# A change to a kernel

A Trainium2 kernel in Tile for eight cores. Each change is traced through the code before it is run; then its result is given, and at the end why.

## The inputs

From the reference program:

~~~python
D_MODEL = 1024
BATCH = 1
SEQ = 256
DEPTH = 1
MEM_LEN = 256
GDN_HEADS = 4
GDN_DK = 128
GDN_DV = 128
GDN_CONV = 4
GDN_CHUNK = 64
SB_HEADS = 8
SB_DH = 64
SB_QBLOCK = 128
MEM_HEADS = 4
MEM_DH = 128
N_BRANCHES = 3
N_EXPERTS = 32
TOP_K = 4
D_FF = D_MODEL
SWIGLU_LIMIT = 7.0
SWIGLU_ALPHA = 1.702
MOE_BLOCK = 128
LN_EPS = 1e-5
NORM_EPS = 1e-6
DEEPNORM_ALPHA = (2 * DEPTH) ** 0.25
DEEPNORM_BETA = (8 * DEPTH) ** -0.25
GDN_QK = GDN_HEADS * GDN_DK
GDN_V = GDN_HEADS * GDN_DV
SB_W = SB_HEADS * SB_DH
MEM_W = MEM_HEADS * MEM_DH
GDN_CONV_CH = 2 * GDN_QK + GDN_V
IN_SIZES = (GDN_QK, GDN_QK, GDN_V, GDN_V, GDN_HEADS, GDN_HEADS, SB_W, SB_W, SB_W, MEM_W, N_BRANCHES * D_MODEL)
D_IN = sum(IN_SIZES)
kernel_name = 'hybrid_gdn_stickbreak_memxattn_moe_deepnorm'
_drawn_inputs = setup_float32
def setup_float32(seed: int = 0) -> dict:
    key = jax.random.key(0)
    ks = jax.random.split(key, 24)
    f32 = jnp.float32
    nrm = lambda k, shape, scale: jax.random.normal(k, shape, f32) * scale
    dt = jnp.exp(jax.random.uniform(ks[5], (DEPTH, GDN_HEADS), f32, np.log(1e-3), np.log(1e-1)))
    return {
        'x': nrm(ks[0], (BATCH, SEQ, D_MODEL), 1.0),
        'mem': nrm(ks[1], (BATCH, MEM_LEN, D_MODEL), 1.0),
        'w_in': nrm(ks[2], (DEPTH, D_MODEL, D_IN), D_MODEL ** -0.5),
        'w_conv': nrm(ks[3], (DEPTH, GDN_CONV, GDN_CONV_CH), GDN_CONV ** -0.5),
        'a_log': jnp.log(jax.random.uniform(ks[4], (DEPTH, GDN_HEADS), f32, 1.0, 16.0)),
        'dt_bias': dt + jnp.log(-jnp.expm1(-dt)),
        'gdn_norm_w': 1.0 + nrm(ks[6], (DEPTH, GDN_DV), 0.01),
        'w_mem_kv': nrm(ks[7], (DEPTH, D_MODEL, 2 * MEM_W), D_MODEL ** -0.5),
        'w_p_gdn': nrm(ks[8], (DEPTH, GDN_V, D_MODEL), GDN_V ** -0.5),
        'w_p_sb': nrm(ks[9], (DEPTH, SB_W, D_MODEL), SB_W ** -0.5),
        'w_p_mem': nrm(ks[10], (DEPTH, MEM_W, D_MODEL), MEM_W ** -0.5),
        'w_o': nrm(ks[11], (DEPTH, D_MODEL, D_MODEL), D_MODEL ** -0.5 * DEEPNORM_BETA),
        'ln1_g': 1.0 + nrm(ks[12], (DEPTH, D_MODEL), 0.01),
        'ln1_b': nrm(ks[13], (DEPTH, D_MODEL), 0.01),
        'w_router': nrm(ks[14], (DEPTH, D_MODEL, N_EXPERTS), D_MODEL ** -0.5),
        'b_router': nrm(ks[15], (DEPTH, N_EXPERTS), 0.01),
        'w_gate_up': nrm(ks[16], (DEPTH, N_EXPERTS, D_MODEL, 2 * D_FF), D_MODEL ** -0.5),
        'b_gate_up': nrm(ks[17], (DEPTH, N_EXPERTS, 2 * D_FF), 0.01),
        'w_down': nrm(ks[18], (DEPTH, N_EXPERTS, D_FF, D_MODEL), D_FF ** -0.5 * DEEPNORM_BETA),
        'b_down': nrm(ks[19], (DEPTH, N_EXPERTS, D_MODEL), 0.01),
        'ln2_g': 1.0 + nrm(ks[20], (DEPTH, D_MODEL), 0.01),
        'ln2_b': nrm(ks[21], (DEPTH, D_MODEL), 0.01),
    }
def setup_float32(seed=0):
    import zlib
    import numpy as np
    out = dict(_drawn_inputs(seed))
    spreads = {}
    factors = {'gdn_norm_w': 31.833,
     'ln1_g': 9.48,
     'ln1_b': 17.524,
     'b_router': 37.821,
     'b_gate_up': 21.418,
     'b_down': 41.865,
     'ln2_g': 200.0,
     'ln2_b': 191.577,
     'mem': 3.528,
     'w_mem_kv': 3.499,
     'w_p_mem': 3.706}
    for name, (base, spread) in spreads.items():
        noise = np.random.default_rng([zlib.crc32(name.encode()), seed]).standard_normal(out[name].shape)
        drawn = base * np.exp(spread * noise) if base else spread * noise
        out[name] = jnp.asarray(drawn.astype(out[name].dtype))
    for name, factor in factors.items():
        out[name] = (out[name] * factor).astype(out[name].dtype)
    return out
def setup_inputs():
    return {k: jnp.asarray(v).astype(jnp.bfloat16) for k, v in setup_float32(0).items()}
~~~

## The kernel

This version passes the check below. Parts that the changes do not touch are left out, as marked.

~~~python
import numpy as np
import concourse.bass as bass
from concourse import mybir
BF = mybir.dt.bfloat16
F32 = mybir.dt.float32
ACT = mybir.ActivationFunctionType
ALU = mybir.AluOpType
AX = mybir.AxisListType
C = 64
ALPHA = 2.0 ** 0.25
GROUPS = [list(range(8))]
class _Arena:
    def __init__(self, pool, start, size):
        self.pool, self.at, self.end = pool, start, start + size
        self.tags = {}
    def tile(self, shape, dtype, name, tag=None, bufs=1):
        n = 2 if dtype == BF else 4
        for d in shape[1:]:
            n *= d
        n = (n + 31) // 32 * 32
        if tag in self.tags:
            return self.pool.tile(shape, dtype, name=name, tag=tag, bufs=bufs, offset=self.tags[tag])
        if tag:
            self.tags[tag] = self.at
        t = self.pool.tile(shape, dtype, name=name, tag=tag or name, bufs=bufs, offset=self.at)
        self.at += n * bufs
        assert self.at <= self.end, (name, self.at, self.end)
        return t
KB = 1024
B_SIZE, M_SIZE = 38 * KB, 44 * KB
GU0 = B_SIZE
D0 = GU0 + 32 * KB
GU1 = D0 + 16 * KB
D1 = GU1 + 32 * KB
# ... lines 35 to 49 left out
def _tables():
# ... lines 51 to 58 left out
    cb = np.concatenate([blk, q4, z], axis=1).astype(ml_dtypes.bfloat16)
    hs = np.zeros((4, 8, 256), np.float32)
    for h in range(4):
# ... lines 62 to 68 stand in the diff
    V, S, P, T, D = nc.vector, nc.scalar, nc.gpsimd, nc.tensor, nc.sync
    x, mem, w_in = ins["x"], ins["mem"], ins["w_in"]
    cb_np, hs_np, fl_np = _tables()
    cb_d = nc.inline_tensor(cb_np, name="cbt")
    hs_d = nc.inline_tensor(hs_np, name="hst")
    fl_d = nc.inline_tensor(fl_np, name="flt")
    pid = nc.partition_id()
    hd = pid // 2
    half = pid % 2
    with tc.sbuf_pool(name="all", bufs=1) as pool:
        pb = _Arena(pool, 0, B_SIZE)
        commG = pb.tile([128, 8, 128], BF, name="commG")
        commM = pb.tile([128, 8, 128], BF, name="commM")
        commS = pb.tile([64, 8, 256], BF, name="commS")
# ... lines 83 to 92 stand in the diff
    V, S, P, T, D = engs
    cb_d, hs_d, fl_d = tabs
    pid, hd, half = ids
    commG, commM, commS, commX, commR, commL, commA, commO = comms
    x, mem, w_in = ins["x"], ins["mem"], ins["w_in"]
    mm = T.matmul
    act_last, act_set = [], [None]
    def use_set(name):
        ld = S.preload_act_table_set(name)
        for i in act_last:
            tc.add_manual_dep(ld.ins, i.ins.name, mybir.DependencyInfo(mybir.DependencyClass.NoSync, mybir.DependencyReason.DATA),
                              reason="table order")
        act_last.clear()
        act_set[0] = ld
    def act_f(*a, **k):
        i = S.activation(*a, **k)
        if act_set[0] is not None:
            tc.add_manual_dep(i.ins, act_set[0].ins.name,
                              mybir.DependencyInfo(mybir.DependencyClass.NoSync, mybir.DependencyReason.DATA),
                              reason="table order")
        act_last.append(i)
        return i
    ident = pb.tile([128, 128], BF, name="ident")
# ... lines 116 to 120 left out
    cb = pb.tile([128, 512], BF, name="cb")
    blkf = pb.tile([128, 128], F32, name="blkf")
    P.memset(onesb[:], 1.0)
    P.affine_select(out=ident[:], in_=onesb[:], pattern=[[1, 128]], compare_op=ALU.is_equal, fill=0.0,
                    base=0, channel_multiplier=-1)
    P.memset(mstrict[:], 1.0)
    for b in (0, 2):
        P.affine_select(out=mstrict[:, b, :], in_=onesb[:], pattern=[[1, 128]], compare_op=ALU.is_gt, fill=0.0,
                        base=0, channel_multiplier=-1)
# ... lines 130 to 136 stand in the diff
    gcol = pb.tile([128, 8, 2], F32, name="gcol")
    srow = pb.tile([128, 32], F32, name="srow")
    crow = pb.tile([128, 32], F32, name="crow")
    gu_t, dn_t = [], []
    dma_chain = []
    def chained(inst):
        if len(dma_chain) >= 4:
            tc.add_manual_dep(inst.ins, dma_chain[-4].ins.name,
                              mybir.DependencyInfo(mybir.DependencyClass.Sync, mybir.DependencyReason.DATA),
                              reason="pace weight loads")
# ... lines 147 to 166 stand in the diff
    with tc.psum_pool(name="ps1", bufs=1) as pp:
        def ps(dt=F32, tag="s", bufs=2):
            n = 512 if dt == F32 else 1024
            return pp.tile([128, n], dt, tag=tag, name="ps_" + tag, bufs=bufs)
        gcnt = [0]
        def psg(dt=F32):
            gcnt[0] += 1
            return ps(dt, f"g{gcnt[0] % 2}", 2)
        def psm(dt=F32):
            return ps(dt, "m", 2)
        xn = pe1.tile([128, 2, 1024], BF, name="xn")
        mn = pe1.tile([128, 2, 1024], BF, name="mn")
        wg4 = pe1.tile([128, 4, 8, 128], BF, name="wg4")
        wab = p1.tile([128, 8, 8], BF, name="wab")
        wsb = pe1.tile([128, 3, 8, 64], BF, name="wsb")
        wmq = pe1.tile([128, 8, 128], BF, name="wmq")
        wkv = pe1.tile([128, 2, 8, 128], BF, name="wkv")
        wgt = pe1.tile([128, 3, 8, 128], BF, name="wgt")
        hs = p1.tile([8, 256], F32, name="hs")
# ... lines 186 to 209 stand in the diff
        wo = p1.tile([128, 8, 128], BF, name="wo")
        xs = p1.tile([128, 2, 128], BF, name="xs")
        wr = p1.tile([128, 8, 32], BF, name="wr")
        wro = p1.tile([128, 32], BF, name="wro")
# ... lines 214 to 238 stand in the diff
        mincl = p1.tile([128, 3, 128], BF, name="mincl")
        tri = p1.tile([128, 128], BF, name="tri")
        ii2 = p1.tile([128, 2, 2, 128], BF, name="ii2")
        ones1 = p1.tile([128, 256], F32, name="ones1")
        P.memset(mincl[:], 1.0)
        for b in (0, 2):
            P.affine_select(out=mincl[:, b, :], in_=onesb[:], pattern=[[1, 128]], compare_op=ALU.is_ge, fill=0.0,
                            base=0, channel_multiplier=-1)
        P.affine_select(out=tri[:], in_=onesb[:], pattern=[[-1, 128]], compare_op=ALU.is_gt, fill=0.0,
                        base=0, channel_multiplier=1)
# ... lines 249 to 251 left out
        for l in range(7):
            n = 1 << l
            view = lev[:, l, :].rearrange("p (b s c) -> p b s c", s=2, c=n)[:, :, 1, :]
            P.affine_select(out=view, in_=neg[:].rearrange("p (b c) -> p b c", c=n),
                            pattern=[[-2 * n, 64 // n], [0, n]], compare_op=ALU.is_ge, fill=0.0, base=0, channel_multiplier=1)
            P.affine_select(out=view, in_=view, pattern=[[2 * n, 64 // n], [0, n]], compare_op=ALU.is_ge, fill=0.0,
                            base=n - 1, channel_multiplier=-1)
        for a in range(2):
            for b in range(2):
# ... lines 261 to 301 stand in the diff
            act_f(out[:], out[:], ACT.Exp, scale=-1.0)
            act_f(out[:], out[:], ACT.Ln, bias=1.0)
            act_f(out[:], out[:], ACT.Exp, scale=-1.0)
        pab = psg()
        proj(pab[0:8, 0:256], wab)
        abr = p1.tile([8, 256], F32, name="abr")
        S.copy(abr[:], pab[0:8, 0:256])
        pa = psg()
        mm(pa[:, 0:256], lhsT=hs[:, 0:128], rhs=abr[:], start=True, stop=True)
# ... lines 311 to 333 left out
        P.tensor_tensor(mb[:, 0:2].rearrange("p a b -> p (a b)"), mstrict[:, 0:2].rearrange("p a b -> p (a b)"), beta[:], ALU.mult)
        P.tensor_tensor(mb[:, 2], mstrict[:, 2], beta[:, 128:256], ALU.mult)
        et = p1.tile([128, 3, 128], F32, name="et")
        V.tensor_scalar(et[:, 0:2].rearrange("p a b -> p (a b)"), gc[:], colv[:, 0:1], 0.0, ALU.subtract, ALU.max)
        V.tensor_scalar(et[:, 2], gc[:, 128:256], colv[:, 1:2], 0.0, ALU.subtract, ALU.max)
        act_f(et[:], et[:], ACT.Exp, scale=nea[:])
# ... lines 340 to 345 stand in the diff
        pn = psg()
        mm(pn[:], lhsT=onesb[:], rhs=sq[:], start=True, stop=True)
        rn = p1.tile([128, 512], F32, name="rn")
        act_f(rn[:], pn[:], ACT.Ln, bias=eps[:, 0:1])
        act_f(rn[:], rn[:], ACT.Exp, scale=-0.5)
        kq = p1.tile([128, 2, 256], BF, name="kq")
        V.tensor_tensor(kq[:, 0], sil[1][:], rn[:, 0:256], ALU.mult)
        P.tensor_tensor(kq[:, 1], sil[0][:], rn[:, 256:512], ALU.mult)
        pk0, pk1 = psg(), psg()
# ... lines 355 to 360 left out
        sc = 128.0 ** -0.5
# ... lines 362 to 425 left out
        mine = bass.ds(half * 128, 128)
        osq = p1.tile([128, 128], BF, name="osq")
        act_f(osq[:], po[:, mine], ACT.Square)
        yz = p1.tile([128, 128], F32, name="yz")
        V.tensor_tensor(yz[:], po[:, mine], zw[:, mine], ALU.mult)
        pno = psg()
        mm(pno[:, 0:128], lhsT=onesb[:], rhs=osq[:], start=True, stop=True)
        ro = p1.tile([128, 128], F32, name="ro")
        act_f(ro[:], pno[:, 0:128], ACT.Ln, bias=eps[:, 1:2], scale=1.0 / 128)
# ... lines 435 to 486 stand in the diff
        proj(p_[0:64, 0:256], wsb[:, 0])
        S.mul(sqT[:], p_[0:64, 0:256], 0.125)
        p_ = ps()
        proj(p_[0:64, 0:256], wsb[:, 1])
        S.copy(skT[:], p_[0:64, 0:256])
        p_ = ps()
        for t in range(2):
            for k in range(8):
                mm(p_[:, t * 64:(t + 1) * 64], lhsT=xT[:, k, t * 128:(t + 1) * 128], rhs=wsb[:, 2, k, :],
# ... lines 496 to 518 left out
        act_f(zz[:], zz[:], ACT.Exp)
        wT = p1.tile([128, 384], BF, name="wT")
        P.tensor_tensor(wT[:], zz[:], msf, ALU.mult)
        pys = ps()
        mm(pys[0:64, 0:128], lhsT=sv[:, 0], rhs=wT[:, 0:128], start=True, stop=True)
        mm(pys[0:64, 128:256], lhsT=sv[:, 0], rhs=wT[:, 128:256], start=True, stop=False)
# ... lines 525 to 530 stand in the diff
        for buf, snd, i in ((commM, sendM, 0), (commS, sendS, 1), (commG, sendG, 2)):
            inc = cc.remote_dma_broadcast_einops(buf[:], snd[:], remote_sem=sems[i], repeat="R p f -> S p R f")
            cc.wait_inc(sems[i], inc, acquire=[buf[:]])
        acc = p1.tile([128, 256], F32, name="acc")
        acc2 = p1.tile([128, 256], F32, name="acc2")
        pM = ps()
        for h in range(4):
            mm(pM[:, 0:256], lhsT=wpm[:, h], rhs=commM[:, 2 * h:2 * h + 2, :].rearrange("p a b -> p (a b)"), start=(h == 0), stop=(h == 3))
        V.scalar_tensor_tensor(acc[:], thg[2][:], 1.0, pM[:, 0:256], ALU.mult, ALU.mult)
# ... lines 540 to 551 left out
        inc = cc.remote_dma_broadcast_einops(commX[:], sendX[:], remote_sem=sems[3], repeat="R p f -> S p R f")
        cc.wait_inc(sems[3], inc, acquire=[commX[:]])
# ... lines 554 to 600 left out
        inc = cc.remote_dma_broadcast_einops(commL[:], sendL[:], remote_sem=sems[4], repeat="R p t f -> S p R t f")
        cc.wait_inc(sems[4], inc, acquire=[commL[:]])
        inc = cc.remote_dma_broadcast_einops(commR[:], sendR[:], remote_sem=sems[5], repeat="R p f -> S p R f")
        cc.wait_inc(sems[5], inc, acquire=[commR[:]])
    with tc.psum_pool(name="psa", bufs=1, reuse_waits="tile") as pa_, tc.psum_pool(name="ps2", bufs=4, reuse_waits="tile") as pp:
        def ps(dt=F32):
            n = 512 if dt == F32 else 1024
            return pp.tile([128, n], dt, tag="ps", name="ps")
# ... lines 609 to 613 left out
        rstd = p2.tile([128, 2], F32, name="rstd")
# ... lines 615 to 620 left out
        lg = p2.tile([128, 2, 32], F32, name="lg")
        top = p2.tile([128, 2, 8], F32, name="top")
        Gm = p2.tile([128, 2, 4], BF, name="Gm")
        nmr = p2.tile([128, 2], F32, name="nmr")
        for t in range(2):
            V.scalar_tensor_tensor(lg[:, t], srow[:], nmu[:, t:t + 1], lr[:, t], ALU.mult, ALU.add)
        V.tensor_tensor(nmr[:], nmu[:], rstd[:], ALU.mult)
        for t in range(2):
            V.scalar_tensor_tensor(lg[:, t], lg[:, t], rstd[:, t:t + 1], crow[:], ALU.mult, ALU.add)
        for t in range(2):
            V.max(top[:, t], lg[:, t])
# ... lines 632 to 640 stand in the diff
        mm(pos[:, 4:8], lhsT=onesb[:], rhs=Gm[:, 0], start=False, stop=True)
        pof = p2.tile([128, 2, 4], F32, name="pof")
        V.scalar_tensor_tensor(pof[:].rearrange("p t e -> p (t e)"), Gm[:].rearrange("p t e -> p (t e)"), -1000.0, pos[:, 0:8],
                               ALU.mult, ALU.add)
        io = p2.tile([128, C], F32, name="io")
# ... lines 646 to 682 stand in the diff
            V.reciprocal(gs[:], gs[:])
            for t in range(2):
                V.tensor_scalar(Gb[:, t], G[:, t, bass.ds(pid * 4, 4)], gs[:, t:t + 1], None, ALU.mult)
            for e in range(4):
                V.scalar_tensor_tensor(Sg[:, :, e, :], Sm[:, e], 0.5, Gb[:, :, e].unsqueeze(2).to_broadcast([128, 2, C]), ALU.mult, ALU.mult)
            for i in range(2):
                pt = ps(BF)
                for t in range(2):
                    T.transpose(pt[:, t * 128:(t + 1) * 128], Sg[:, t, 2 * i:2 * i + 2, :].rearrange("p e c -> p (e c)"), ident[:])
                S.copy(SgT[i][:], pt[:, 0:256])
            pt = ps(BF)
            for t in range(2):
# ... lines 695 to 719 stand in the diff
        ye = None
        for e in range(4):
            gu, dn = gu_t[e], dn_t[e]
            act = acts[e // 2]
            for f2 in range(4):
                ph = ps()
                gl_ = p2.tile([128, 2 * C], F32, tag="glu", name="glu", bufs=2)
                li = p2.tile([128, 2 * C], F32, tag="lin", name="lin", bufs=2)
                for g in range(2):
                    for j in range(2):
                        o = ph[:, (g * 2 + j) * C:(g * 2 + j + 1) * C]
                        for k in range(8):
                            mm(o, lhsT=gu[f2][:, g, k, j * 128:(j + 1) * 128], rhs=xg[e][:, k], start=(k == 0), stop=(k == 7))
                        r = e * 16 + g * 8 + f2 * 2 + j
                        V.tensor_scalar((li if g else gl_)[:, j * C:(j + 1) * C], o, bcol[:, r:r + 1], 8.0 if g else 7.0, ALU.add, ALU.min)
                th = p2.tile([128, 2 * C], F32, tag="tha", name="tha", bufs=2)
                act_f(th[:], gl_[:], ACT.Tanh, scale=0.851)
                V.scalar_tensor_tensor(li[:], li[:], -6.0, gl_[:], ALU.max, ALU.mult)
                V.scalar_tensor_tensor(act[:, 2 * f2:2 * f2 + 2, (e % 2) * C:(e % 2 + 1) * C], th[:].rearrange("p (j c) -> p j c", j=2), 1.0,
# ... lines 739 to 791 stand in the diff
        V.bn_stats(st2[:], pf[:, 0:256])
        V.bn_aggr(ss[:], st2[:])
        V.scalar_tensor_tensor(ss[:, 1:2], ss[:, 0:1], ss[:, 0:1], ss[:, 1:2], ALU.mult, ALU.add)
        pst = ps()
        mm(pst[:, 0:2], lhsT=blkf[:], rhs=ss[:], start=True, stop=True)
# ... lines 797 to 800 left out
        act_f(var[:], var[:], ACT.Ln, bias=eps[:, 2:3], scale=-1.0)
        act_f(var[:], var[:], ACT.Exp, scale=-0.5)
# ... lines 803 to 810 stand in the diff
~~~

## The check

Each version is built for the chip and then run in the instruction-level simulator with its race detector on. The run must end, and the outputs must be finite and agree with the reference within bounds. A version can fail by a data race, a semaphore race, a deadlock, NaN or inf, wrong values, a read of memory that it has not written, or a refusal by the build. The simulator fills memory that was never written with NaN and refuses most reads of bytes that still belong to an earlier tile. Tile gives a tile its slot at its first write; tiles of one tag take their slots in the order in which the code first writes them, while other ready work may be reordered; a deadlock over slots is found when the kernel is built. The race detector takes semaphore waits and drains, with what follows from them, as order. Queue order serves between TensorE's matmuls and transposes, except in the row-tile case below; on another engine it does not order a compute instruction's write after an earlier compute instruction's read, whatever the distance. It also counts as data races, when nothing orders them, two engines on one PSUM bank and 32-partition quadrant, reads included; two matmuls from different row tiles of one tiling mode into one bank and quadrant; and two Pool instructions in which different Q7 cores both read or both write the same 16 partitions, the cores being counted from each operand's start partition. A wait on an engine's compute instruction covers its earlier compute instructions. Most reads of SBUF or PSUM bytes last written under another tensor's name are refused, padding included.

## Change 1, to the kernel above

~~~diff
--- before.py
+++ after.py
@@ -62,7 +62,8 @@
         hs[h, h, 0:128] = 1.0
         hs[h, 4 + h, 128:256] = 1.0
     fl = np.zeros((8, 128), np.float32)
-    fl[0] = ALPHA
+    for c in range(8):
+        fl[c, 16 * c:16 * c + 16] = 1.0
     return cb, hs, fl
 def kernel(tc, ins, outs):
     nc = tc.nc
@@ -83,10 +84,10 @@
         commX = pb.tile([128, 8, 256], BF, name="commX")
         commR = pb.tile([128, 8, 256], BF, name="commR")
         commL = pb.tile([128, 8, 2, 38], F32, name="commL")
-        commA = [pb.tile([128, 1024], BF, name=f"commA{t}") for t in range(2)]
+        commA = [pb.tile([128, 2, 256], BF, name=f"commA{q}") for q in range(4)]
         commO = pb.tile([128, 8, 256], BF, name="commO")
-        shared = [commG[:], commM[:], commS[:], commX[:], commR[:], commL[:], commA[0][:], commA[1][:], commO[:]]
-        with tc.collective(replica_groups=GROUPS, shared_outs=shared, sems=9) as cc:
+        shared = [commG[:], commM[:], commS[:], commX[:], commR[:], commL[:], *[a[:] for a in commA], commO[:]]
+        with tc.collective(replica_groups=GROUPS, shared_outs=shared, sems=11) as cc:
             _body(tc, nc, ins, outs, cc, pb, pool, (V, S, P, T, D), (cb_d, hs_d, fl_d),
                   (pid, hd, half), (commG, commM, commS, commX, commR, commL, commA, commO))
 def _body(tc, nc, ins, outs, cc, pb, pool, engs, tabs, ids, comms):
@@ -130,7 +131,8 @@
     bdr = pb.tile([4, 1024], BF, name="bdr")
     bgu = pb.tile([64, 128], BF, name="bgu")
     bcol = pb.tile([128, 64], F32, name="bcol")
-    lnr = pb.tile([2, 1024], BF, name="lnr")
+    g1r = pb.tile([4, 256], BF, name="g1r")
+    b1r = pb.tile([4, 256], BF, name="b1r")
     g2r = pb.tile([4, 256], BF, name="g2r")
     b2r = pb.tile([4, 256], BF, name="b2r")
     flag = pb.tile([128, 1], F32, name="flag")
@@ -147,20 +149,22 @@
         dma_chain.append(inst)
     def load_expert(e, gu, dn):
         wg = ins["w_gate_up"][0, e].rearrange("(k p) (g f c) -> p f g k c", p=128, g=2, f=4)
-        wd = ins["w_down"][0, e].rearrange("(k p) f -> p k f", p=128)
+        wd = ins["w_down"][0, e].rearrange("(k p) (q c) -> p q k c", p=128, q=4)
         for f in range(4):
             for g in range(2):
                 for k in range(0, 8, 4):
                     chained(D.dma_start(out=gu[f][:, g, k:k + 4, :], in_=wg[:, f, g, k:k + 4, :]))
-        for k in range(8):
-            chained(D.dma_start(out=dn[:, k, :], in_=wd[:, k, :]))
+        for q in range(4):
+            for k in range(0, 8, 4):
+                chained(D.dma_start(out=dn[q][:, k:k + 4, :], in_=wd[:, q, k:k + 4, :]))
     pe1 = _Arena(pool, GU1, 32 * KB)
     p1 = _Arena(pool, D1, END - D1)
     p2 = _Arena(pool, M0, M_SIZE)
     def weights(e):
         base = (GU0, GU1, GU2, GU0)[e]
         gu = [pool.tile([128, 2, 8, 256], BF, name=f"wgu{e}_{f}", tag=f"wgu{e}_{f}", offset=base + f * 8 * KB) for f in range(4)]
-        dn = pool.tile([128, 8, 1024], BF, name=f"wd{e}", tag=f"wd{e}", offset=(D0, D1, D0, D1)[e])
+        dn = [pool.tile([128, 8, 256], BF, name=f"wd{e}_{q}", tag=f"wd{e}_{q}", offset=(D0, D1, D0, D1)[e] + q * 4 * KB)
+              for q in range(4)]
         gu_t.append(gu)
         dn_t.append(dn)
         load_expert(e, gu, dn)
@@ -186,24 +190,6 @@
         wcr = p1.tile([4, 3, 128], BF, name="wcr")
         sca = p1.tile([128, 2], BF, name="sca")
         gdw = p1.tile([128, 1], BF, name="gdw")
-        D.dma_start(out=xn[:], in_=x[0].rearrange("(t p) d -> p t d", p=128))
-        for i in range(3):
-            D.dma_start(out=wg4[:, i], in_=w_in[0, :, bass.ds(hd * 128 + 512 * i, 128)].rearrange("(k p) c -> p k c", p=128))
-        D.dma_start(out=wcr[:], in_=ins["w_conv"][0].rearrange("j (i c) -> j i c", i=3)[:, :, bass.ds(hd * 128, 128)])
-        D.dma_start(out=wab[:], in_=w_in[0, :, 2048:2056].rearrange("(k p) c -> p k c", p=128))
-        D.dma_start(out=hs[:], in_=hs_d[bass.ds(hd, 1)].rearrange("o r c -> (o r) c"))
-        D.dma_start(out=sca[:, 0:1], in_=ins["a_log"][0:1, bass.ds(hd, 1)].partition_broadcast(128).rearrange("p o c -> p (o c)"))
-        D.dma_start(out=sca[:, 1:2], in_=ins["dt_bias"][0:1, bass.ds(hd, 1)].partition_broadcast(128).rearrange("p o c -> p (o c)"))
-        D.dma_start(out=wg4[:, 3], in_=w_in[0, :, bass.ds(hd * 128 + 1536, 128)].rearrange("(k p) c -> p k c", p=128))
-        D.dma_start(out=gdw[:], in_=ins["gdn_norm_w"][0].rearrange("(p o) -> p o", o=1))
-        D.dma_start(out=mn[:], in_=mem[0].rearrange("(t p) d -> p t d", p=128))
-        D.dma_start(out=wmq[:], in_=w_in[0, :, bass.ds(hd * 128 + 3592, 128)].rearrange("(k p) c -> p k c", p=128))
-        for i in range(2):
-            D.dma_start(out=wkv[:, i], in_=ins["w_mem_kv"][0, :, bass.ds(hd * 128 + 512 * i, 128)].rearrange("(k p) c -> p k c", p=128))
-        for i in range(3):
-            D.dma_start(out=wsb[:, i], in_=w_in[0, :, bass.ds(pid * 64 + 2056 + 512 * i, 64)].rearrange("(k p) c -> p k c", p=128))
-        for i in range(3):
-            D.dma_start(out=wgt[:, i], in_=w_in[0, :, bass.ds(pid * 128 + 4104 + 1024 * i, 128)].rearrange("(k p) c -> p k c", p=128))
         wpm = p1.tile([128, 4, 128], BF, name="wpm")
         wps = p1.tile([64, 8, 128], BF, name="wps")
         wpg = p1.tile([128, 4, 128], BF, name="wpg")
@@ -214,25 +200,49 @@
         lnc = p1.tile([8, 2, 128], BF, name="lnc")
         gown = p1.tile([128, 1], BF, name="gown")
         brr = p1.tile([1, 32], BF, name="brr")
-        D.dma_start(out=wpm[:], in_=ins["w_p_mem"][0].rearrange("(k p) c -> p k c", p=128))
-        D.dma_start(out=wps[:], in_=ins["w_p_sb"][0].rearrange("(k p) c -> p k c", p=64))
-        D.dma_start(out=wpg[:], in_=ins["w_p_gdn"][0].rearrange("(k p) c -> p k c", p=128))
-        D.dma_start(out=wo[:], in_=ins["w_o"][0].rearrange("(k p) c -> p k c", p=128))
-        D.dma_start(out=xs[:], in_=x[0, :, bass.ds(pid * 128, 128)].rearrange("(t p) c -> p t c", p=128))
-        D.dma_start(out=wr[:], in_=ins["w_router"][0].rearrange("(k p) e -> p k e", p=128))
-        D.dma_start(out=wro[:], in_=ins["w_router"][0, bass.ds(pid * 128, 128), :])
-        D.dma_start(out=lnc[:, 0], in_=ins["ln1_g"][0].rearrange("(k c) -> k c", k=8))
-        D.dma_start(out=lnc[:, 1], in_=ins["ln1_b"][0].rearrange("(k c) -> k c", k=8))
-        D.dma_start(out=gown[:], in_=ins["ln1_g"][0, bass.ds(pid * 128, 128)].rearrange("(p o) -> p o", o=1))
-        D.dma_start(out=brr[:], in_=ins["b_router"][0:1, :])
-        D.dma_start(out=cb[:], in_=cb_d[:, :])
-        D.dma_start(out=bdr[:], in_=ins["b_down"][0])
-        D.dma_start(out=bgu[:], in_=ins["b_gate_up"][0].rearrange("e (k c) -> (e k) c", k=16))
-        D.dma_start(out=lnr[0:1, :], in_=ins["ln1_g"][0:1, :])
-        D.dma_start(out=lnr[1:2, :], in_=ins["ln1_b"][0:1, :])
-        D.dma_start(out=g2r[:], in_=ins["ln2_g"][0].rearrange("(q c) -> q c", q=4))
-        D.dma_start(out=b2r[:], in_=ins["ln2_b"][0].rearrange("(q c) -> q c", q=4))
-        D.dma_start(out=flag[:], in_=fl_d[bass.ds(pid, 1), :].rearrange("o p -> p o"))
+        def cols(off, n=128):
+            return w_in[0, :, bass.ds(off, n)].rearrange("(k p) c -> p k c", p=128)
+        def load(out, in_):
+            D.dma_start(out=out, in_=in_)
+        for t in range(2):
+            load(xn[:, t], x[0, t * 128:(t + 1) * 128, :])
+        load(wab[:], w_in[0, :, 2048:2056].rearrange("(k p) c -> p k c", p=128))
+        load(hs[:], hs_d[bass.ds(hd, 1)].rearrange("o r c -> (o r) c"))
+        load(sca[:, 0:1], ins["a_log"][0:1, bass.ds(hd, 1)].partition_broadcast(128).rearrange("p o c -> p (o c)"))
+        load(sca[:, 1:2], ins["dt_bias"][0:1, bass.ds(hd, 1)].partition_broadcast(128).rearrange("p o c -> p (o c)"))
+        load(wcr[:], ins["w_conv"][0].rearrange("j (i c) -> j i c", i=3)[:, :, bass.ds(hd * 128, 128)])
+        for i in (1, 0, 2):
+            load(wg4[:, i], cols(hd * 128 + 512 * i))
+        for i in range(3):
+            load(wsb[:, i], cols(pid * 64 + 2056 + 512 * i, 64))
+        load(mn[:], mem[0].rearrange("(t p) d -> p t d", p=128))
+        load(wkv[:, 0], ins["w_mem_kv"][0, :, bass.ds(hd * 128, 128)].rearrange("(k p) c -> p k c", p=128))
+        load(wmq[:], cols(hd * 128 + 3592))
+        load(wkv[:, 1], ins["w_mem_kv"][0, :, bass.ds(hd * 128 + 512, 128)].rearrange("(k p) c -> p k c", p=128))
+        load(gdw[:], ins["gdn_norm_w"][0].rearrange("(p o) -> p o", o=1))
+        load(wg4[:, 3], cols(hd * 128 + 1536))
+        load(wro[:], ins["w_router"][0, bass.ds(pid * 128, 128), :])
+        load(lnc[:, 0], ins["ln1_g"][0].rearrange("(k c) -> k c", k=8))
+        load(wgt[:, 2], cols(pid * 128 + 4104 + 2048))
+        load(lnc[:, 1], ins["ln1_b"][0].rearrange("(k c) -> k c", k=8))
+        load(gown[:], ins["ln1_g"][0, bass.ds(pid * 128, 128)].rearrange("(p o) -> p o", o=1))
+        load(wgt[:, 1], cols(pid * 128 + 4104 + 1024))
+        load(brr[:], ins["b_router"][0:1, :])
+        load(bgu[:], ins["b_gate_up"][0].rearrange("e (k c) -> (e k) c", k=16))
+        load(wgt[:, 0], cols(pid * 128 + 4104))
+        load(flag[:], fl_d[bass.ds(pid, 1), :].rearrange("o p -> p o"))
+        load(g1r[:], ins["ln1_g"][0].rearrange("(q c) -> q c", q=4))
+        load(wpm[:], ins["w_p_mem"][0].rearrange("(k p) c -> p k c", p=128))
+        load(b1r[:], ins["ln1_b"][0].rearrange("(q c) -> q c", q=4))
+        load(wps[:], ins["w_p_sb"][0].rearrange("(k p) c -> p k c", p=64))
+        load(g2r[:], ins["ln2_g"][0].rearrange("(q c) -> q c", q=4))
+        load(wpg[:], ins["w_p_gdn"][0].rearrange("(k p) c -> p k c", p=128))
+        load(b2r[:], ins["ln2_b"][0].rearrange("(q c) -> q c", q=4))
+        load(wo[:], ins["w_o"][0].rearrange("(k p) c -> p k c", p=128))
+        load(bdr[:], ins["b_down"][0])
+        load(wr[:], ins["w_router"][0].rearrange("(k p) e -> p k e", p=128))
+        load(xs[:], x[0, :, bass.ds(pid * 128, 128)].rearrange("(t p) c -> p t c", p=128))
+        load(cb[:], cb_d[:, :])
         weights(0)
         lev = p1.tile([128, 7, 128], BF, name="lev")
         neg = p1.tile([128, 64], BF, name="neg")
@@ -261,41 +271,19 @@
                 P.tensor_copy(ii2[:, a, b, :], ident[:])
         xT = p1.tile([128, 8, 256], BF, name="xT")
         mT = p1.tile([128, 8, 256], BF, name="mT")
-        for src, dst in ((xn, xT), (mn, mT)):
+        def transposes(src, dst, pool_):
             for t in range(2):
-                pt = psg(BF) if dst is xT else psm(BF)
+                pt = pool_(BF)
                 for k in range(8):
                     T.transpose(pt[:, k * 128:(k + 1) * 128], src[:, t, k * 128:(k + 1) * 128], ident[:])
                 if t == 0:
                     S.copy(dst[:, :, 0:128], pt[:].rearrange("p (k c) -> p k c", k=8))
                 else:
                     V.tensor_copy(dst[:, :, 128:256], pt[:].rearrange("p (k c) -> p k c", k=8))
+        transposes(xn, xT, psg)
         def proj(out, w, src=xT, n=256):
             for k in range(8):
                 mm(out, lhsT=w[:, k, :], rhs=src[:, k, :], start=(k == 0), stop=(k == 7))
-        pc = psg(BF)
-        for i in range(3):
-            T.transpose(pc[:, i * 4:i * 4 + 4], wcr[:, i, :], ident[0:4, 0:4])
-        wcv = p1.tile([128, 12], F32, name="wcv")
-        V.tensor_copy(wcv[:], pc[:, 0:12])
-        diag = p1.tile([128, 12, 128], BF, name="diag")
-        for i in range(12):
-            V.tensor_scalar(diag[:, i, :], ident[:], wcv[:, i:i + 1], None, ALU.mult)
-        sil = []
-        for i in range(3):
-            pq = psg()
-            proj(pq[:, 0:256], wg4[:, i])
-            pre = p1.tile([128, 259], BF, name=f"pre{i}")
-            V.memset(pre[:, 0:3], 0.0)
-            S.copy(pre[:, 3:259], pq[:, 0:256])
-            pv = psg()
-            for j in range(4):
-                mm(pv[:, 0:256], lhsT=diag[:, i * 4 + j, :], rhs=pre[:, j:j + 256], start=(j == 0), stop=(j == 3))
-            th = p1.tile([128, 256], F32, name=f"th{i}")
-            act_f(th[:], pv[:, 0:256], ACT.Tanh, scale=0.5)
-            s2 = p1.tile([128, 256], BF if i == 2 else F32, name=f"s2{i}")
-            V.scalar_tensor_tensor(s2[:], th[:], 1.0, pv[:, 0:256], ALU.add, ALU.mult)
-            sil.append(s2)
         use_set("natural_log_exp_and_others")
         def sigmoid(out, src, at=0):
             V.tensor_scalar(out[:], src[:, at:at + 256], -80.0, None, ALU.max)
@@ -340,6 +328,31 @@
         eb = p1.tile([128, 3, 128], F32, name="eb")
         V.tensor_tensor(eb[:], et[:], mb[:], ALU.mult)
         P.tensor_tensor(et[:], et[:], mincl[:], ALU.mult)
+        pc = psg(BF)
+        for i in range(3):
+            T.transpose(pc[:, i * 4:i * 4 + 4], wcr[:, i, :], ident[0:4, 0:4])
+        wcv = p1.tile([128, 12], F32, name="wcv")
+        V.tensor_copy(wcv[:], pc[:, 0:12])
+        diag = p1.tile([128, 12, 128], BF, name="diag")
+        for i in range(12):
+            V.tensor_scalar(diag[:, i, :], ident[:], wcv[:, i:i + 1], None, ALU.mult)
+        use_set("exp_and_others")
+        sil = [None] * 3
+        for i in (1, 0, 2):
+            pq = psg()
+            proj(pq[:, 0:256], wg4[:, i])
+            pre = p1.tile([128, 259], BF, name=f"pre{i}")
+            V.memset(pre[:, 0:3], 0.0)
+            S.copy(pre[:, 3:259], pq[:, 0:256])
+            pv = psg()
+            for j in range(4):
+                mm(pv[:, 0:256], lhsT=diag[:, i * 4 + j, :], rhs=pre[:, j:j + 256], start=(j == 0), stop=(j == 3))
+            th = p1.tile([128, 256], F32, name=f"th{i}")
+            act_f(th[:], pv[:, 0:256], ACT.Tanh, scale=0.5)
+            s2 = p1.tile([128, 256], BF if i == 2 else F32, name=f"s2{i}")
+            V.scalar_tensor_tensor(s2[:], th[:], 1.0, pv[:, 0:256], ALU.add, ALU.mult)
+            sil[i] = s2
+        use_set("natural_log_exp_and_others")
         sq = p1.tile([128, 512], BF, name="sq")
         act_f(sq[:, 0:256], sil[1][:], ACT.Square)
         act_f(sq[:, 256:512], sil[0][:], ACT.Square)
@@ -435,52 +448,6 @@
         act_f(ro[:], ro[:], ACT.Exp, scale=-0.5)
         sendG = p1.tile([128, 128], BF, name="sendG")
         V.tensor_tensor(sendG[:], yz[:], ro[:], ALU.mult)
-        thg = []
-        for b in range(3):
-            pg = ps()
-            proj(pg[:, 0:256], wgt[:, b])
-            tg = p1.tile([128, 256], F32, name=f"thg{b}")
-            sigmoid(tg, pg)
-            thg.append(tg)
-        mq = p1.tile([128, 256], F32, name="mq")
-        mk = p1.tile([128, 256], F32, name="mk")
-        pm = psm()
-        proj(pm[:, 0:256], wmq)
-        S.mul(mq[:], pm[:, 0:256], sc)
-        pm = psm()
-        proj(pm[:, 0:256], wkv[:, 0], src=mT)
-        S.copy(mk[:], pm[:, 0:256])
-        pm = psm()
-        for t in range(2):
-            for k in range(8):
-                mm(pm[:, t * 128:(t + 1) * 128], lhsT=mT[:, k, t * 128:(t + 1) * 128], rhs=wkv[:, 1, k, :],
-                   start=(k == 0), stop=(k == 7))
-        mv = p1.tile([128, 2, 128], BF, name="mv")
-        S.copy(mv[:], pm[:, 0:256].rearrange("p (t c) -> p t c", t=2))
-        pS = psm()
-        for t in range(2):
-            mm(pS[:, t * 256:(t + 1) * 256], lhsT=mq[:, t * 128:(t + 1) * 128], rhs=mk[:], start=True, stop=True)
-        nmx = p1.tile([128, 2], F32, name="nmx")
-        V.tensor_reduce(nmx[:], pS[:].rearrange("p (t c) -> p t c", t=2), AX.X, ALU.max, negate=True)
-        pe_ = p1.tile([128, 2, 256], F32, name="pe_")
-        sm = p1.tile([128, 2], F32, name="sm")
-        for t in range(2):
-            act_f(pe_[:, t], pS[:, t * 256:(t + 1) * 256], ACT.Exp, bias=nmx[:, t:t + 1], accum_out=sm[:, t:t + 1])
-        V.reciprocal(sm[:], sm[:])
-        pb16 = p1.tile([128, 2, 256], BF, name="pb16")
-        for t in range(2):
-            V.tensor_scalar(pb16[:, t], pe_[:, t], sm[:, t:t + 1], None, ALU.mult)
-        pT_ = psm(BF)
-        for m in range(2):
-            for t in range(2):
-                T.transpose(pT_[:, m * 256 + t * 128:m * 256 + (t + 1) * 128], pb16[:, t, m * 128:(m + 1) * 128], ident[:])
-        pTs = p1.tile([128, 2, 256], BF, name="pTs")
-        V.tensor_copy(pTs[:], pT_[:, 0:512].rearrange("p (m c) -> p m c", m=2))
-        pym = psm()
-        for m in range(2):
-            mm(pym[:, 0:256], lhsT=mv[:, m], rhs=pTs[:, m], start=(m == 0), stop=(m == 1))
-        sendM = p1.tile([128, 128], BF, name="sendM")
-        S.copy(sendM[:], pym[:, bass.ds(half * 128, 128)])
         sqT = p1.tile([64, 256], BF, name="sqT")
         skT = p1.tile([64, 256], BF, name="skT")
         p_ = ps()
@@ -525,6 +492,53 @@
         mm(pys[0:64, 128:256], lhsT=sv[:, 1], rhs=wT[:, 256:384], start=False, stop=True)
         sendS = p1.tile([64, 256], BF, name="sendS")
         S.copy(sendS[:], pys[0:64, 0:256])
+        transposes(mn, mT, psm)
+        mq = p1.tile([128, 256], F32, name="mq")
+        mk = p1.tile([128, 256], F32, name="mk")
+        pm = psm()
+        proj(pm[:, 0:256], wmq)
+        S.mul(mq[:], pm[:, 0:256], sc)
+        pm = psm()
+        proj(pm[:, 0:256], wkv[:, 0], src=mT)
+        S.copy(mk[:], pm[:, 0:256])
+        pm = psm()
+        for t in range(2):
+            for k in range(8):
+                mm(pm[:, t * 128:(t + 1) * 128], lhsT=mT[:, k, t * 128:(t + 1) * 128], rhs=wkv[:, 1, k, :],
+                   start=(k == 0), stop=(k == 7))
+        mv = p1.tile([128, 2, 128], BF, name="mv")
+        S.copy(mv[:], pm[:, 0:256].rearrange("p (t c) -> p t c", t=2))
+        pS = psm()
+        for t in range(2):
+            mm(pS[:, t * 256:(t + 1) * 256], lhsT=mq[:, t * 128:(t + 1) * 128], rhs=mk[:], start=True, stop=True)
+        nmx = p1.tile([128, 2], F32, name="nmx")
+        V.tensor_reduce(nmx[:], pS[:].rearrange("p (t c) -> p t c", t=2), AX.X, ALU.max, negate=True)
+        pe_ = p1.tile([128, 2, 256], F32, name="pe_")
+        sm = p1.tile([128, 2], F32, name="sm")
+        for t in range(2):
+            act_f(pe_[:, t], pS[:, t * 256:(t + 1) * 256], ACT.Exp, bias=nmx[:, t:t + 1], accum_out=sm[:, t:t + 1])
+        V.reciprocal(sm[:], sm[:])
+        pb16 = p1.tile([128, 2, 256], BF, name="pb16")
+        for t in range(2):
+            V.tensor_scalar(pb16[:, t], pe_[:, t], sm[:, t:t + 1], None, ALU.mult)
+        pT_ = psm(BF)
+        for m in range(2):
+            for t in range(2):
+                T.transpose(pT_[:, m * 256 + t * 128:m * 256 + (t + 1) * 128], pb16[:, t, m * 128:(m + 1) * 128], ident[:])
+        pTs = p1.tile([128, 2, 256], BF, name="pTs")
+        V.tensor_copy(pTs[:], pT_[:, 0:512].rearrange("p (m c) -> p m c", m=2))
+        pym = psm()
+        for m in range(2):
+            mm(pym[:, 0:256], lhsT=mv[:, m], rhs=pTs[:, m], start=(m == 0), stop=(m == 1))
+        sendM = p1.tile([128, 128], BF, name="sendM")
+        S.copy(sendM[:], pym[:, bass.ds(half * 128, 128)])
+        thg = [None] * 3
+        for b in (2, 1, 0):
+            pg = psm()
+            proj(pg[:, 0:256], wgt[:, b])
+            tg = p1.tile([128, 256], F32, name=f"thg{b}")
+            sigmoid(tg, pg)
+            thg[b] = tg
         weights(1)
         weights(2)
         sems = cc.sems
@@ -632,9 +646,12 @@
         for t in range(2):
             V.tensor_scalar(Gm[:, t], lg[:, t, bass.ds(pid * 4, 4)], top[:, t, 3:4], None, ALU.is_ge)
         xh = p2.tile([128, 2, 1024], BF, name="xh")
-        for t in range(2):
-            act_f(xh[:, t].rearrange("p (r c) -> p r c", r=8), commR[:, :, t * 128:(t + 1) * 128],
-                  ACT.Identity, scale=rstd[:, t:t + 1], bias=nmr[:, t:t + 1])
+        ntop = p2.tile([128, 2], F32, name="ntop")
+        ex = p2.tile([128, 2, 32], F32, name="ex")
+        P.tensor_scalar(ntop[:], top[:, :, 0], -1.0, None, ALU.mult)
+        for t in range(2):
+            act_f(ex[:, t], lg[:, t], ACT.Exp, bias=ntop[:, t:t + 1])
+        use_set("exp_and_others")
         pos = ps()
         mm(pos[:, 0:4], lhsT=mstrict[:, 0], rhs=Gm[:, 0], start=True, stop=True)
         mm(pos[:, 4:8], lhsT=mstrict[:, 0], rhs=Gm[:, 1], start=True, stop=False)
@@ -646,37 +663,44 @@
         P.iota(io[:], pattern=[[1, C]], base=-1000, channel_multiplier=0, allow_small_or_imprecise_dtypes=True)
         Sm = p2.tile([128, 4, 2, C], BF, name="Sm")
         xg = [p2.tile([128, 8, C], BF, name=f"xg{e}") for e in range(4)]
-        def gather(e):
+        def onehot(e):
             V.tensor_tensor(Sm[:, e], pof[:, :, e].unsqueeze(2).to_broadcast([128, 2, C]),
                             io[:].unsqueeze(1).to_broadcast([128, 2, C]), ALU.is_equal)
-            pg = ps()
-            for k in range(8):
-                for t in range(2):
-                    mm(pg[:, k * C:(k + 1) * C], lhsT=xh[:, t, k * 128:(k + 1) * 128], rhs=Sm[:, e, t, :], start=(t == 0), stop=(t == 1))
-            for k in range(8):
-                if k % 2:
-                    act_f(xg[e][:, k], pg[:, k * C:(k + 1) * C], ACT.Identity, scale=gcol[:, k, 0:1], bias=gcol[:, k, 1:2])
+        def gather(e):
+            for hf in range(2):
+                pg = ps()
+                for k4 in range(4):
+                    k = hf * 4 + k4
+                    for t in range(2):
+                        mm(pg[:, k4 * C:(k4 + 1) * C], lhsT=xh[:, t, k * 128:(k + 1) * 128], rhs=Sm[:, e, t, :], start=(t == 0), stop=(t == 1))
+                if hf == 0:
+                    for k in range(4):
+                        act_f(xg[e][:, k], pg[:, k * C:(k + 1) * C], ACT.Identity, scale=gcol[:, k, 0:1], bias=gcol[:, k, 1:2])
                 else:
-                    V.tensor_scalar(xg[e][:, k], pg[:, k * C:(k + 1) * C], gcol[:, k, 0:1], gcol[:, k, 1:2], ALU.mult, ALU.add)
+                    xt = p2.tile([128, 4, C], F32, tag="xt", name="xt", bufs=2)
+                    V.tensor_tensor(xt[:], pg[:, 0:4 * C].rearrange("p (k c) -> p k c", k=4), gcol[:, 4:8, 0:1].to_broadcast([128, 4, C]), ALU.mult)
+                    V.tensor_tensor(xg[e][:, 4:8], xt[:], gcol[:, 4:8, 1:2].to_broadcast([128, 4, C]), ALU.add)
+        onehot(0)
+        for t in range(2):
+            V.tensor_scalar(xh[:, t].rearrange("p (r c) -> p r c", r=8), commR[:, :, t * 128:(t + 1) * 128], rstd[:, t:t + 1], nmr[:, t:t + 1],
+                            ALU.mult, ALU.add)
         gather(0)
-        ntop = p2.tile([128, 2], F32, name="ntop")
-        ex = p2.tile([128, 2, 32], F32, name="ex")
+        for e in range(1, 4):
+            onehot(e)
         G = p2.tile([128, 2, 32], F32, name="G")
         gs = p2.tile([128, 2], F32, name="gs")
         Gb = p2.tile([128, 2, 4], BF, name="Gb")
-        P.tensor_scalar(ntop[:], top[:, :, 0], -1.0, None, ALU.mult)
-        for t in range(2):
-            act_f(ex[:, t], lg[:, t], ACT.Exp, bias=ntop[:, t:t + 1])
-        use_set("exp_and_others")
         Sg = p2.tile([128, 2, 4, C], BF, name="Sg")
         SgT = [p2.tile([128, 256], BF, name=f"SgT{i}") for i in range(2)]
         GT = p2.tile([4, 256], BF, name="GT")
-        ya = [[pa_.tile([128, 512], F32, name=f"ya{t}{h}") for h in range(2)] for t in range(2)]
-        lrow_at = p2.at
-        lrow = p2.tile([128, 2, 1024], BF, name="lrow")
-        lsel = p2.tile([2, 2, 128], BF, name="lsel")
-        res = p2.tile([128, 2, 1024], BF, name="res")
-        tmp_at = p2.at
+        ya = [pa_.tile([128, 2, 256], F32, name=f"ya{q}") for q in range(4)]
+        g2 = p2.tile([128, 256], F32, name="g2")
+        b2 = p2.tile([128, 256], F32, name="b2")
+        g1 = p2.tile([128, 256], F32, name="g1")
+        b1 = p2.tile([128, 256], F32, name="b1")
+        zo = p2.tile([128, 256], BF, name="zo")
+        resown = p2.tile([128, 256], BF, name="resown")
+        yb = [p2.tile([128, 2, 256], BF, name=f"yb{q}") for q in range(4)]
         def scatter_setup():
             for t in range(2):
                 V.scalar_tensor_tensor(G[:, t], lg[:, t], top[:, t, 3:4], ex[:, t], ALU.is_ge, ALU.mult, accum_out=gs[:, t:t + 1])
@@ -695,25 +719,25 @@
                 T.transpose(pt[0:4, t * 128:(t + 1) * 128], Gb[:, t], ident[:])
             V.tensor_copy(GT[:], pt[0:4, 0:256])
         def residual_setup():
-            P.memset(lsel[:], 1.0)
-            for i in range(2):
-                P.affine_select(out=lsel[:, i], in_=lsel[:, i], pattern=[[0, 128]], compare_op=ALU.is_equal, fill=0.0,
-                                base=-i, channel_multiplier=1)
-            for i in range(2):
-                for hh in range(2):
-                    pt = ps()
-                    mm(pt[:], lhsT=lsel[:, i], rhs=lnr[:, hh * 512:(hh + 1) * 512], start=True, stop=True)
-                    S.copy(lrow[:, i, hh * 512:(hh + 1) * 512], pt[:])
-            tmp = p2.tile([128, 1024], F32, name="tmp")
+            for q in range(4):
+                for t in range(2):
+                    mm(ya[q][:, t], lhsT=GT[:, t * 128:(t + 1) * 128], rhs=bdr[:, q * 256:(q + 1) * 256], start=(t == 0), stop=False)
+            V.tensor_scalar(zo[:], cb[:, 256:512], flag[:], None, ALU.mult)
+            for gr, br, go, bo, sc_ in ((g1r, b1r, g1, b1, ALPHA), (g2r, b2r, g2, b2, 1.0)):
+                pq = ps()
+                mm(pq[:, 0:256], lhsT=cb[0:4, 128:256], rhs=gr[:], start=True, stop=True)
+                mm(pq[:, 256:512], lhsT=cb[0:4, 128:256], rhs=br[:], start=True, stop=True)
+                S.mul(go[:], pq[:, 0:256], sc_)
+                S.mul(bo[:], pq[:, 256:512], sc_)
+            px = ps()
             for t in range(2):
-                P.tensor_tensor(tmp[:], xh[:, t], lrow[:, 0], ALU.mult)
-                P.tensor_tensor(tmp[:], tmp[:], lrow[:, 1], ALU.add)
-                P.tensor_scalar(res[:, t], tmp[:], flag[:], None, ALU.mult)
-            for t in range(2):
-                for hh in range(2):
-                    o = ya[t][hh][:]
-                    mm(o, lhsT=GT[:, t * 128:(t + 1) * 128], rhs=bdr[:, hh * 512:(hh + 1) * 512], start=True, stop=False)
-                    mm(o, lhsT=ident[:], rhs=res[:, t, hh * 512:(hh + 1) * 512], start=False, stop=False)
+                for q in range(4):
+                    i = t * 4 + q
+                    mm(px[:, 0:256], lhsT=zo[:, 128 - 64 * t - q:256 - 64 * t - q], rhs=xh[:, t, q * 256:(q + 1) * 256],
+                       start=(i == 0), stop=(i == 7))
+            V.tensor_tensor(g1[:], px[:, 0:256], g1[:], ALU.mult)
+            V.tensor_tensor(resown[:], g1[:], b1[:], ALU.add)
+            V.tensor_copy(blkf[:], cb[:, 0:128])
         acts = [p2.tile([128, 8, 128], BF, name=f"act{i}") for i in range(2)]
         for i in range(2):
             P.memset(acts[i][:], 0.0)
@@ -739,53 +763,37 @@
                                        li[:].rearrange("p (j c) -> p j c", j=2), ALU.add, ALU.mult)
             if e < 3:
                 gather(e + 1)
-            if e == 0:
-                scatter_setup_done = False
+            rows = slice((e % 2) * C, (e % 2 + 1) * C)
             if e % 2 == 0:
-                ye = p2.tile([128, 1024], BF, tag="ye", name="ye", bufs=2)
-            py = [ps(), ps()]
-            for k in range(8):
-                for hh in range(2):
-                    mm(py[hh][:], lhsT=act[:, k, :], rhs=dn[:, k, hh * 512:(hh + 1) * 512], start=(k == 0), stop=(k == 7))
-            rows = slice((e % 2) * C, (e % 2 + 1) * C)
-            S.copy(ye[rows, 0:512], py[0][rows, :])
-            V.tensor_copy(ye[rows, 512:1024], py[1][rows, :])
+                ye = [p2.tile([128, 256], BF, tag=f"ye{q}", name="ye", bufs=2) for q in range(4)]
             if e == 0:
                 weights(3)
-            if e == 2:
+            if e == 1:
                 scatter_setup()
                 residual_setup()
-            if e == 1:
-                ye1 = ye
-            if e % 2 == 1 and e == 3:
-                use_set("natural_log_exp_and_others")
-                for i, y_ in enumerate((ye1, ye)):
+            for q in range(4):
+                py = ps()
+                for k in range(8):
+                    mm(py[:, 0:256], lhsT=act[:, k, :], rhs=dn[q][:, k, :], start=(k == 0), stop=(k == 7))
+                if e == 3:
+                    V.tensor_copy(ye[q][rows], py[rows, 0:256])
+                else:
+                    S.copy(ye[q][rows], py[rows, 0:256])
+                if e % 2 == 1:
                     for t in range(2):
-                        for hh in range(2):
-                            mm(ya[t][hh][:], lhsT=SgT[i][:, t * 128:(t + 1) * 128], rhs=y_[:, hh * 512:(hh + 1) * 512],
-                               start=False, stop=(i == 1))
-        p2.at = lrow_at
-        yb = [p2.tile([128, 1024], BF, name=f"yb{t}") for t in range(2)]
-        p2.at = tmp_at
-        for t in range(2):
-            S.copy(yb[t][:, 0:512], ya[t][0][:])
-            V.tensor_copy(yb[t][:, 512:1024], ya[t][1][:])
-            inc = cc.remote_dma_broadcast_einops(commA[t][:], yb[t][:], remote_sem=cc.sems[6 + t], rearrange="R (S a) f -> S (R a) f")
-            cc.wait_inc(cc.sems[6 + t], inc, acquire=[commA[t][:]])
-        g2 = p2.tile([128, 256], F32, name="g2")
-        b2 = p2.tile([128, 256], F32, name="b2")
-        pq = ps()
-        mm(pq[:, 0:256], lhsT=cb[0:4, 128:256], rhs=g2r[:], start=True, stop=True)
-        mm(pq[:, 256:512], lhsT=cb[0:4, 128:256], rhs=b2r[:], start=True, stop=True)
-        S.copy(g2[:], pq[:, 0:256])
-        S.copy(b2[:], pq[:, 256:512])
-        V.tensor_copy(blkf[:], cb[:, 0:128])
+                        mm(ya[q][:, t], lhsT=SgT[e // 2][:, t * 128:(t + 1) * 128], rhs=ye[q][:], start=False, stop=(e == 3 and t == 1))
+                if e == 3:
+                    if q == 0:
+                        use_set("natural_log_exp_and_others")
+                    S.copy(yb[q][:], ya[q][:])
+                    inc = cc.remote_dma_broadcast_einops(commA[q][:], yb[q][:], remote_sem=cc.sems[6 + q],
+                                                         rearrange="R (S a) t f -> S (R a) t f")
+                    cc.wait_inc(cc.sems[6 + q], inc, acquire=[commA[q][:]])
         pf = ps()
-        for t in range(2):
-            for q in range(4):
-                i = t * 4 + q
-                mm(pf[:, 0:256], lhsT=cb[:, 384 - 64 * t - q:512 - 64 * t - q], rhs=commA[t][:, q * 256:(q + 1) * 256],
-                   start=(i == 0), stop=(i == 7))
+        mm(pf[:, 0:256], lhsT=ident[:], rhs=resown[:], start=True, stop=False)
+        for q in range(4):
+            for t in range(2):
+                mm(pf[:, 0:256], lhsT=cb[:, 384 - 64 * t - q:512 - 64 * t - q], rhs=commA[q][:, t], start=False, stop=(q == 3 and t == 1))
         st2 = p2.tile([128, 6], F32, name="st2")
         ss = p2.tile([128, 2], F32, name="ss")
         jk = p2.tile([128, 256], F32, name="jk")
@@ -803,8 +811,8 @@
         V.scalar_tensor_tensor(jk[:], pf[:, 0:256], m2[:, 0:1], g2[:], ALU.subtract, ALU.mult)
         ob = pb.tile([128, 256], BF, name="ob")
         V.scalar_tensor_tensor(ob[:], jk[:], var[:], b2[:], ALU.mult, ALU.add)
-        inc = cc.remote_dma_broadcast_einops(commO[:], ob[:], remote_sem=cc.sems[8], repeat="R p f -> S p R f")
-        cc.wait_inc(cc.sems[8], inc, acquire=[commO[:]])
+        inc = cc.remote_dma_broadcast_einops(commO[:], ob[:], remote_sem=cc.sems[10], repeat="R p f -> S p R f")
+        cc.wait_inc(cc.sems[10], inc, acquire=[commO[:]])
         dst = outs[0][0].rearrange("(t r a) (q c) -> t (a q) r c", t=2, r=8, q=4)
         for t in range(2):
             (nc.scalar if t else D).dma_start(out=dst[t], in_=commO[t * 64:(t + 1) * 64, :, :])
~~~

### Trace

**Step 1. Hunks in order.**
- `fl`: row c becomes 1.0 on partitions 16c..16c+15.
- `commA`: two [128,1024] become four [128,2,256]. `sems` 9 becomes 11.
- `lnr` gives way to `g1r`, `b1r` [4,256].
- `dn`: one [128,8,1024] becomes four [128,8,256] at 4 KiB steps.
- Loads are reordered. `xn` is split by t.
- Conv and Tanh move after `et`, between two new `use_set` calls. mT transposes, memory attention and `thg` move after `sendS`. `thg` goes to tag "m".
- Phase 2: `xh` moves to VectorE. `ex` and `use_set` move earlier. `gather` splits in two banks. New tag "xt".
- `ya`, `yb`, `ye` are per q. The residual becomes `resown`.
- Scatter runs at e=1 and e=3, with sends per q on sems 6..9. The output uses sem 10.

**Step 2. Flag, `zo` and residual indices.**
`cb[:, 384 - 64 * t - q:512 - 64 * t - q]` is z from column 128-64t-q. `zo[:, 128 - 64 * t - q:256 - 64 * t - q]` is the same window over `cb[:,256:512]` times flag. Bounds: t=0,q=0 gives 128:256; t=1,q=3 gives 61:189; both lie inside 256.

Does the selector match the received rows? For core c, `"R (S a) t f -> S (R a) t f"` sends rows 16c+a of tile t to partitions 16R+a. The window sums partitions 16R+a into one row over R. With the flag, only 16c+a survive, so `px` picks xh of the core's own tokens at exactly that row. The construction of z is left out, but both users share it, so the mapping agrees if the rows 16R+a of z are the same for every R.

**Step 3. Scale of the residual.**
Before, core 0 alone carried ALPHA over the whole residual, and eight parts were summed. Now each owner adds `g1*px + b1` once through `mm(pf[:, 0:256], lhsT=ident[:], rhs=resown[:], start=True, stop=False)`. `S.mul(go[:], pq[:, 0:256], sc_)` puts ALPHA into both g1 and b1, giving ALPHA*(xh*g+b). The rows of `g1r` follow q as those of `g2r` do, through the same `cb[0:4, 128:256]`. The residual is counted once.

**Step 4. `ya` accumulation and the bits.**
Each `ya[q]` is 2*256*4 = 2048 bytes, one bank. Four, plus four "ps" slots, make 8 banks.

Initial trips: t=0 has `start=True` and clears the whole bank across all four quadrants (M=128). t=1 has start False onto columns 256..511, whose bits are then clear, so it overwrites. The Trainium skill's PSUM page gives this as a valid idiom for disjoint columns.

Could the t=1 matmul be moved ahead of t=0? Same-bank TensorE accesses within a tensor keep queue order under the bank tracking, and TensorE matmuls complete in program order. At e=1 and e=3, `start=False` adds on set bits. For t=0 no final flag is given at e=3; the same page says `last_mm` has no observable effect on hardware, and t=1's matmul into the same bank at e=3 carries `stop=True`. `S.copy(yb[q][:], ya[q][:])` follows both writes by bank dependency.

The K=4 start and K=128 additions are not two row tiles of one mode.

**Step 5. `ye` and scatter order.**
e=0 allocates `ye[q]` and fills partitions 0:64. e=1 fills 64:128, then `rhs=ye[q][:]` reads all 128. e=2 takes the second slot, e=3 completes it. Is SgT[0] ready at e=1? `scatter_setup()` and then `residual_setup()` stand before the q loop under `if e == 1:`, so SgT, GT and the `ya` start come first. Sm for e=0..3 is written by `onehot(0)` and the loop `for e in range(1, 4)` before that. `act` columns 64:128 are zeros at e=0 from the memset, and e=1's overwrite waits for e=0's readers.

**Step 6. Slots and weights(3).**
`weights(3)` now precedes e=0's down projection in code. gu3 lies over gu0, whose matmuls for e=0 are already written. dn3[q] lies at D1 over dn1[q], still to be read at e=1. Could dn3 overwrite dn1 or close a cycle? dn3's DMA waits for the release of dn1[q], which depends on all its accessors. Those need dn1, act and a "ps" slot, none of which needs dn3. dn0 is at D0 and untouched until dn2, loaded earlier by weights(2), has taken its place.

That last sentence needs correcting: weights(2) places dn2 at D0 over dn0, so its DMA is held until e=0's down projection has read dn0. gu3 and dn3 queue behind it. e=0's projection needs nothing from those DMAs, so the chain drains in order 0, 1, 2, 3.

The pacing dependency only points to the fourth earlier DMA, so no backward edge exists.

**Step 7. PSUM tags.**
In "ps" each of pg, ph, py, pt, pq, px is read before the next few arrive; four slots serve. `px` waits on g1, made from an earlier `pq` by ScalarE; no later tile is needed. In phase 1, pc and six conv tiles, seven psg calls, move behind pab/pa; the count before `pn` is unchanged, so later tags keep parity. The moved-over stretch merely swaps g0 and g1. Lines 311-333 are left out. "m" is used sequentially by transposes, pm, pS, pT_, pym and three pg.

**Step 8. Moved readers.**
`sc` stands before mq. mT is written by `transposes(mn, mT, psm)` before its projections. mn, wkv, wmq, wgt are read before weights(1) in code, so GU1's reuse waits for them. `sil` is filled in order 1,0,2 and first read in the printed lines at `sq`. `blkf` is copied at e=1 and read at `pst`. `cb` is loaded last in the initial loads; its readers carry dependencies.

**Step 9. Activation tables.**
`sigmoid` and et's Exp come under the natural-log set; Tanh comes after `use_set("exp_and_others")`, then the log set returns before Ln. ex's Exp exists in both sets. All expert Tanh calls precede e=3's q==0 switch, whose load depends on every member of `act_last`; the final Ln depends on that load.

**Step 10. Operands.**
`V.tensor_tensor(xt[:], pg..., gcol[:, 4:8, 0:1]...)` has one PSUM input; the second add has only SBUF inputs. Shapes are [128,4,64]. `xh` uses two fp32 pointer scalars, legal as a pair. nmr and rstd are written above. `px*g1` writes g1 in place with full coincidence. No Pool instruction gains a PSUM operand, and no DMA does.

The gather halves use separate banks: ScalarE on one, VectorE on the other.

**Step 11. Space.**
pb: `lnr` 2048 bytes becomes 2*512, and commA stays 4096, so it shrinks. pe1 is unchanged. p2's printed tiles: xh, xg, g/b rows, yb, acts, ye at 4096 each (24576), xt 2048, the glu group 3072, Sm, Sg, SgT, jk 1024 each (4096), zo, resown and GT 1536, and small ones near 1.6 KiB: about 37 KB of 45056. The few unseen tiles in 609-620 are row statistics by the names used.

yb no longer overlays lrow, so no bytes pass between names there.

**Step 12. Remote transfers.**
Indices 0..5, 6..9 and 10 are distinct within 11. Each send has its own `wait_inc` with `acquire=[commA[q][:]]` and its own yb[q], so no two sends share a semaphore or buffer. `pf` reads commA[q] only after it.

**Step 13. Weighing.**
No fault was found. The riskiest new access is the t=1 write into `ya[q]` without a start of its own; it closes on `start=(t == 0)` clearing the whole bank first. Remaining doubt lies in left-out lines that might use a moved name. The forecast is a pass.

Verdict before the run: it passes the check (chance of passing: 84 in 100).

### Result

The version passed the check.

## Why change 1 passed

A near version read memory that it had not written, or went out of bounds:

~~~text
concourse.bass_interp.WorkerFailure: Worker process crashed during simulation: 1 (exit code 1), 2 (exit code 1), 3 (exit code 1), 6 (exit code 1), 7 (exit code 1)
Worker 1 raised RuntimeError: Attempt to read data for sbuf tensor Sm_1057 (id: 198) accessed memory that's potentially conflicting with
- xx_576 (line 22, id: 123)
(The other workers' errors are in this exception's `raised`, and on stderr.)
~~~

From that version to this one:

~~~diff
--- before.py
+++ after.py
@@ -664,7 +664,8 @@
         Sm = p2.tile([128, 4, 2, C], BF, name="Sm")
         xg = [p2.tile([128, 8, C], BF, name=f"xg{e}") for e in range(4)]
-        def gather(e):
+        def onehot(e):
             V.tensor_tensor(Sm[:, e], pof[:, :, e].unsqueeze(2).to_broadcast([128, 2, C]),
                             io[:].unsqueeze(1).to_broadcast([128, 2, C]), ALU.is_equal)
+        def gather(e):
             for hf in range(2):
                 pg = ps()
@@ -680,8 +681,11 @@
                     V.tensor_tensor(xt[:], pg[:, 0:4 * C].rearrange("p (k c) -> p k c", k=4), gcol[:, 4:8, 0:1].to_broadcast([128, 4, C]), ALU.mult)
                     V.tensor_tensor(xg[e][:, 4:8], xt[:], gcol[:, 4:8, 1:2].to_broadcast([128, 4, C]), ALU.add)
+        onehot(0)
         for t in range(2):
             V.tensor_scalar(xh[:, t].rearrange("p (r c) -> p r c", r=8), commR[:, :, t * 128:(t + 1) * 128], rstd[:, t:t + 1], nmr[:, t:t + 1],
                             ALU.mult, ALU.add)
         gather(0)
+        for e in range(1, 4):
+            onehot(e)
         G = p2.tile([128, 2, 32], F32, name="G")
         gs = p2.tile([128, 2], F32, name="gs")
@@ -718,5 +722,5 @@
             for q in range(4):
                 for t in range(2):
-                    mm(ya[q][:, t], lhsT=GT[:, t * 128:(t + 1) * 128], rhs=bdr[:, q * 256:(q + 1) * 256], start=True, stop=False)
+                    mm(ya[q][:, t], lhsT=GT[:, t * 128:(t + 1) * 128], rhs=bdr[:, q * 256:(q + 1) * 256], start=(t == 0), stop=False)
             V.tensor_scalar(zo[:], cb[:, 256:512], flag[:], None, ALU.mult)
             for gr, br, go, bo, sc_ in ((g1r, b1r, g1, b1, ALPHA), (g2r, b2r, g2, b2, 1.0)):
@@ -778,5 +782,5 @@
                 if e % 2 == 1:
                     for t in range(2):
-                        mm(ya[q][:, t], lhsT=SgT[e // 2][:, t * 128:(t + 1) * 128], rhs=ye[q][:], start=False, stop=(e == 3))
+                        mm(ya[q][:, t], lhsT=SgT[e // 2][:, t * 128:(t + 1) * 128], rhs=ye[q][:], start=False, stop=(e == 3 and t == 1))
                 if e == 3:
                     if q == 0:
~~~

The riskiest point is `if e == 1:` with `scatter_setup()`. Its loop `for e in range(4)` reads all four slices of `Sm` through `Sm[:, e]`. By that moment the code has called only `gather(0)`, `gather(1)` and `gather(2)`; `gather(3)` comes at e=2.

In the near version the `is_equal` write of `Sm[:, e]` sat inside `gather`, so slice 3 had no writer before the read. The tile already held its slot, but those bytes still carried an earlier tile's data. The message says so: a read of `Sm_1057` conflicts with `xx_576`. It does not name the slice, but the printed code does: slice 3 is the only one that has no writer by then. The tile `xx` stands in lines left out.

The passing version moves the write into `onehot`, calls `onehot(0)` before `gather(0)` and runs `for e in range(1, 4)` directly after it. All four slices therefore have a writer earlier in the code, and the dependency holds `scatter_setup` behind it.

The kernel before change 1 also wrote `Sm` in `gather`, but called `scatter_setup()` under `if e == 2:`, after `gather(3)`. The deciding rule comes from the check and the message: most reads of bytes that still belong to an earlier tile are refused, this read of `Sm` among them.

On a chip. No chip run of this version is shown, and a pass in the simulator leaves that open.

The trace in hindsight. The forecast was right. Step 5 decided it: "Sm for e=0..3 is written by onehot(0) and the loop" before `scatter_setup()`. That is the very line the near version lacked.

Step 7 is loose in "`px` waits on g1", which holds for the read that frees `px` and not for its writes: the matmuls into `px` read `zo` and `xh`; only the later `V.tensor_tensor(g1[:], px[:, 0:256], g1[:], ALU.mult)` reads `g1`. The slot conclusion survives.

Step 6 corrected its own dn0 remark. Step 11 guessed the tiles of lines 609-620; its printed sum recounts to 35,328 bytes plus small tiles, under 45,056. Steps 2 and 7 leaned on left-out lines. The pass settles in the simulator the doubts about z, space and slots.

To carry over. When a consumer that loops over all slices of a tile is moved to an earlier trip, list which slices have been written by that trip, because a tile holding its slot may still have slices with another tile's bytes.
